# A change to a kernel

A Trainium2 kernel in raw Bass. Each change is traced through the code before it is run; then its result is given, and at the end why.

## The inputs

From the reference program:

~~~python
D_MODEL = 1024
BATCH = 1
SEQ = 256
DEPTH = 1
POOL_WINDOWS = (2, 4, 8, 16)
POOL_WIDTH = D_MODEL // 2
POOL_GROUP = POOL_WIDTH // len(POOL_WINDOWS)
HEAD_DIM = 64
ATTN_GROUPS = ((128, 1), (512, 4), (2048, 16))
HEADS_PER_GROUP = 4
N_HEADS = HEADS_PER_GROUP * len(ATTN_GROUPS)
ATTN_WIDTH = N_HEADS * HEAD_DIM
ATTN_OUT_WIDTH = HEADS_PER_GROUP * HEAD_DIM
ATTN_BLOCK = 128
ROT_DIM = HEAD_DIM // 4
ROPE_THETA = 500000.0
N_BRANCHES = 2
IN_WIDTH = POOL_WIDTH + 3 * ATTN_WIDTH + N_BRANCHES * D_MODEL
N_EXPERTS = 32
TOP_K = 4
D_EXPERT = D_MODEL
SWIGLU_ALPHA = 1.702
SWIGLU_LIMIT = 7.0
MOE_BLOCK = 256
DN_ALPHA = (2.0 * DEPTH) ** 0.25
DN_BETA = (8.0 * DEPTH) ** -0.25
LN_EPS = 1e-5
NEG_INF = -1e30
kernel_name = "hybrid_pool_dilated_attn_moe_deepnorm_adaln"
_drawn_inputs = setup_inputs
def setup_inputs(seed: int = 0) -> dict:
    key = jax.random.key(seed)
    ks = jax.random.split(key, 26)
    nrm = lambda k, shape, s: jax.random.normal(k, shape, jnp.float32) * s
    Dd, L = D_MODEL, DEPTH
    G = len(POOL_WINDOWS)
    x = jax.random.normal(ks[0], (BATCH, SEQ, Dd), jnp.float32)
    c = jax.random.normal(ks[1], (BATCH, Dd), jnp.float32)
    offs = jax.random.randint(ks[2], (BATCH, 1), 0, 4096, jnp.int32)
    positions = (jnp.arange(SEQ, dtype=jnp.int32)[None, :] + offs).astype(jnp.int32)
    return {
        "x": x,
        "c": c,
        "positions": positions,
        "w_ada": nrm(ks[3], (L, Dd, 6 * Dd), 0.1 * Dd ** -0.5),
        "b_ada": nrm(ks[4], (L, 6 * Dd), 0.01),
        "w_in": nrm(ks[5], (L, Dd, IN_WIDTH), Dd ** -0.5),
        "pool_w": nrm(ks[6], (L, G, POOL_GROUP, POOL_GROUP), POOL_GROUP ** -0.5),
        "pool_scale": 1.0 + nrm(ks[7], (L, POOL_WIDTH), 0.1),
        "w_pool_out": nrm(ks[8], (L, POOL_WIDTH, Dd), POOL_WIDTH ** -0.5),
        "w_attn_out": nrm(ks[9], (L, ATTN_OUT_WIDTH, Dd), ATTN_OUT_WIDTH ** -0.5),
        "w_o": nrm(ks[10], (L, Dd, Dd), DN_BETA * Dd ** -0.5),
        "ln1_g": 1.0 + nrm(ks[11], (L, Dd), 0.02),
        "ln1_b": nrm(ks[12], (L, Dd), 0.02),
        "w_router": nrm(ks[13], (L, Dd, N_EXPERTS), Dd ** -0.5),
        "b_router": nrm(ks[14], (L, N_EXPERTS), 0.01),
        "w_gate": nrm(ks[15], (L, N_EXPERTS, Dd, D_EXPERT), Dd ** -0.5),
        "b_gate": nrm(ks[16], (L, N_EXPERTS, D_EXPERT), 0.01),
        "w_up": nrm(ks[17], (L, N_EXPERTS, Dd, D_EXPERT), Dd ** -0.5),
        "b_up": nrm(ks[18], (L, N_EXPERTS, D_EXPERT), 0.01),
        "w_down": nrm(ks[19], (L, N_EXPERTS, D_EXPERT, Dd), DN_BETA * D_EXPERT ** -0.5),
        "b_down": nrm(ks[20], (L, N_EXPERTS, Dd), 0.01),
        "ln2_g": 1.0 + nrm(ks[21], (L, Dd), 0.02),
        "ln2_b": nrm(ks[22], (L, Dd), 0.02),
    }
def setup_inputs(seed=0):
    import zlib
    import numpy as np
    out = dict(_drawn_inputs(seed))
    spreads = {}
    factors = {'b_router': 3.385,
     'b_gate': 22.614,
     'b_up': 33.017,
     'b_down': 8.0,
     'ln2_g': 7.593,
     'ln2_b': 7.795}
    for name, (base, spread) in spreads.items():
        noise = np.random.default_rng([zlib.crc32(name.encode()), seed]).standard_normal(out[name].shape)
        drawn = base * np.exp(spread * noise) if base else spread * noise
        out[name] = __import__('jax').numpy.asarray(drawn.astype(out[name].dtype))
    for name, factor in factors.items():
        out[name] = (out[name] * factor).astype(out[name].dtype)
    return out
~~~

## The kernel

This version passes the check below. Parts that the changes do not touch are left out, as marked.

~~~python
import math
from contextlib import ExitStack
import numpy as np
import concourse.bass as bass
from concourse import mybir
F32 = mybir.dt.float32
BF16 = mybir.dt.bfloat16
I32 = mybir.dt.int32
U32 = mybir.dt.uint32
ALU = mybir.AluOpType
ACT = mybir.ActivationFunctionType
AX = mybir.AxisListType
P = 128
D = 1024
S = 256
NT = S // P
KT = D // P
HALF = 512
# ... lines 19 to 21 left out
HEAD_DIM = 64
GROUPS = ((128, 1), (512, 4), (2048, 16))
NG = len(GROUPS)
HEAD_SLOTS = 4
# ... lines 26 to 29 left out
NE = 32
TOP_K = 4
CAP = 64
# ... lines 33 to 39 left out
SLOTS = 8
# ... lines 41 to 57 left out
C_IDENT, C_TRI = 0, 128
C_RANKS, C_EXPERTS, C_PICK, C_RCNT = 256, 320, 352, 384
C_FREQ, C_EPS, C_DROP1, C_DROP2, C_ONE, C_TURN = 448, 449, 450, 451, 452, 453
N_CONST = 454
SWAP = [(p + ROT_DIM // 2) % ROT_DIM if p < ROT_DIM else p for p in range(32)]
PADDED = NE + 2
# ... lines 64 to 96 left out
def layer_kernel(nc, x, c, positions, w_ada, b_ada, w_in, pool_w, pool_scale, w_pool_out, w_attn_out, w_o,
# ... lines 98 to 100 left out
    with ctx:
        def sb(name, shape, dt=F32):
            return ctx.enter_context(nc.sbuf_tensor(name, shape, dt))
        def sem(name):
            return ctx.enter_context(nc.semaphore(name))
        ring = sb("ring", [P, SLOTS * SLOT])
        const = sb("const", [P, N_CONST])
        x_tok = sb("x_tok", [P, NT, D])
        ln_tok = sb("ln_tok", [P, NT * D])
        feat_region = sb("feat_region", [P, KT * S])
        pool_region = sb("pool_region", [P, 2048])
        gate_region = sb("gate_region", [P, 4096])
        attn_region = sb("attn_region", [P, 704])
        acc_region = sb("acc_region", [P, 1024])
        row_region = sb("row_region", [P, 4096])
# ... lines 116 to 118 left out
        def view(t, start, size, dt=F32, parts=P):
            a = t[0:parts, start:start + size]
            return a if dt is F32 else a.bitcast(dt)
# ... lines 122 to 134 left out
        u2 = xn
# ... lines 136 to 152 left out
        shift2, scale2 = small[:, 86:94], small[:, 94:102]
        stats = small[:, 40:64].rearrange("p (t h s) -> p t h s", t=NT, h=2)
        moments = small[:, 64:68].rearrange("p (t s) -> p t s", t=NT)
        std, rstd = small[:, 68:70], small[:, 70:72]
# ... lines 157 to 164 left out
        top_f = view(attn_region, 96, 16).rearrange("p (t k) -> p t k", t=NT)
        top_e = view(attn_region, 112, 8).rearrange("p (t k) -> p t k", t=NT)
        top_n, top_s, top_r = (view(attn_region, 120 + 2 * k, 2) for k in range(3))
        terms = view(attn_region, 128, NT * TOP_K * NE).rearrange("p (t k e) -> p t k e", t=NT, k=TOP_K)
        weight = view(attn_region, 384, NT * PADDED).rearrange("p (t e) -> p t e", t=NT)
        rank1 = view(attn_region, 452, NT * PADDED).rearrange("p (t e) -> p t e", t=NT)
        chosen = view(attn_region, 520, 32, BF16).rearrange("p (t e) -> p t e", t=NT)
# ... lines 172 to 178 stand in the diff
        h = view(feat_region, 1024, HALF)
# ... lines 180 to 188 stand in the diff
        scaled_ident = view(acc_region, 0, P)
        y_late = x_tok[:, 0, 0:HALF]
        ident = const[:, C_IDENT:C_IDENT + P]
        ranks = const[:, C_RANKS:C_RANKS + CAP]
        one = const[:, C_ONE:C_ONE + 1]
        eps = const[:, C_EPS:C_EPS + 1]
        bank2_3 = ctx.enter_context(nc.psum_tensor("bank2_3", [P, 2 * HALF], F32))
        bank = [bank2_3[:, (b - 2) * HALF:(b - 1) * HALF] if b in (2, 3) else
                ctx.enter_context(nc.psum_tensor(f"bank{b}", [P, HALF], F32)) for b in range(8)]
        T_BANKS = (4, 0, 1)
        G_BANK, U_BANK, Y_BANK, M_BANK = bank[4], bank[5], bank[6], bank[7]
        last_h_banks = (G_BANK[:, 0:S], M_BANK[:, 0:S])
        def slot(s):
            return ring[:, s * SLOT:(s + 1) * SLOT]
        ADA_BANK, COL_BANK = bank[4], bank[5]
        def unit_view(u):
# ... lines 205 to 211 left out
            return s[:, 0:k * D].rearrange("p (k n) -> p k n", k=k)
        def ada1_source(k):
            return w_ada[0][k * P:(k + 1) * P, 0:4 * HALF]
        def unit_source(u):
# ... lines 216 to 218 left out
            elif kind == "in":
                w = w_in[0][:, IN_COLS[j][0]:IN_COLS[j][1]]
            elif kind == "o":
                w = w_o[0][HALF * j:HALF * (j + 1), :]
            else:
                w = (w_attn_out if kind == "attn_out" else w_pool_out)[0]
            return w.rearrange("(k p) n -> p k n", p=P)
        expert_rows = [w[0].rearrange("e k n -> (e k) n") for w in (w_gate, w_up, w_down)]
        def expert_view(m):
# ... lines 228 to 234 stand in the diff
        def feature_cols(k):
            return slice(HALF * (k // 4) + k % 4, HALF * (k // 4 + 1), 4)
        ld_x, ld_c, ld_const, ld_masks = [sem("ld_x0"), sem("ld_x1")], sem("ld_c"), sem("ld_const"), sem("ld_masks")
        ld_b_ada, ld_pos, ld_pool, ld_bias = sem("ld_b_ada"), sem("ld_pos"), sem("ld_pool"), sem("ld_bias")
        ld_ln1, ld_router, ld_b_down, ld_ln2 = sem("ld_ln1"), sem("ld_router"), sem("ld_b_down"), sem("ld_ln2")
        slot_landed = [sem(f"slot{s}_landed") for s in range(SLOTS)]
# ... lines 241 to 259 left out
        first_x_sel_ready = sem("first_x_sel_ready")
# ... lines 261 to 273 left out
        attn_done = sem("attn_done")
        attn_t_ready = sem("attn_t_ready")
        pool_chain = sem("pool_chain")
        pooled = sem("pooled")
# ... lines 278 to 289 stand in the diff
        weight_ready = sem("weight_ready")
        weight_t_done = sem("weight_t_done")
        weight_t_ready = sem("weight_t_ready")
        rank_done = sem("rank_done")
        tri_ready = sem("tri_ready")
        moe_chain = sem("moe_chain")
# ... lines 296 to 302 left out
        extra_landed = [sem("extra0_landed"), sem("extra1_landed")]
        y_cleared = sem("y_cleared")
        scatter_t_cleared = sem("scatter_t_cleared")
# ... lines 306 to 309 left out
        picked = sem("picked")
        scatter_ready = sem("scatter_ready")
        gather_done = sem("gather_done")
# ... lines 313 to 344 left out
        def _(sp):
            for t in range(NT):
                sp.dma_start(x_tok[:, t, :], x[0, t * P:(t + 1) * P, :]).then_inc(ld_x[t], 16)
            def wait_used(u):
                if u[0] == "ada1":
                    sp.wait_ge(ada1_used, 2 * u[1] + 2)
                elif u[0] == "ada":
                    sp.wait_ge(acc_ready, u[1] - 3)
                elif u[0] == "in":
                    sp.wait_ge(job_done, max(n for n, (v, _) in enumerate(jobs) if v == u) + 1)
                elif u[0] == "o":
                    sp.wait_ge(mix_done, 2 * NT)
                else:
                    sp.wait_ge(branch_done, KT // 2)
            for n, u in enumerate(FRONT):
                if n >= FRONT_SLOTS:
                    wait_used(FRONT[n - FRONT_SLOTS])
                if u[0] == "ada1":
                    for q in range(2):
                        k = 2 * u[1] + q
                        sp.dma_start(unit_view(u)[:, q, :], ada1_source(k)).then_inc(ada1_landed[k], 16)
                    continue
                sp.dma_start(unit_view(u), unit_source(u)).then_inc(slot_landed[n % FRONT_SLOTS], 16)
            last_in_slot = {n % FRONT_SLOTS: u for n, u in enumerate(FRONT)}
            for m in range(SLOTS):
                if RING[m] < FRONT_SLOTS:
                    wait_used(last_in_slot[RING[m]])
                else:
                    sp.wait_ge(attn_done, 1)
                sp.dma_start(expert_view(m), expert_source(m // UNITS, m % UNITS)) \
                  .then_inc(slot_landed[RING[m]], 16)
            def source(m):
                return expert_source(m // UNITS, m % UNITS)
            sp.wait_ge(u2_ready, 2 * NT)
# ... lines 379 to 386 stand in the diff
                before = m - EXTRA - SLOTS
                if before == SLOTS:
                    sp.wait_ge(pe_unit_used, SLOTS + 1)
                    for r, w in enumerate((ln2_g, ln2_b)):
                        sp.dma_start(ln_rows[:, r, :], w.to_broadcast([P, D])).then_inc(ld_ln2, 16)
                sp.wait_ge(pe_unit_used, before + 1 if before < SLOTS else before + EXTRA + 1)
                sp.dma_start(expert_view(m - EXTRA), source(m)) \
                  .then_inc(slot_landed[RING[(m - EXTRA) % SLOTS]], 16)
            def load_unit(i, n):
                sp.wait_ge(pe_unit_used, i * (BODY * UNITS) + (n - SLOTS + 1))
                sp.dma_start(expert_view(n - EXTRA), expert_source(i * BODY + n // UNITS, n % UNITS)) \
                  .then_inc(slot_landed[RING[(n - EXTRA) % SLOTS]], 16)
            with sp.Fori(1, TURNS - 1) as i:
# ... lines 400 to 403 left out
            for k in range(UNITS):
                n = (BODY - 1) * UNITS + k
                sp.wait_ge(pe_unit_used, (TURNS - 1) * (BODY * UNITS) + (n - SLOTS + 1))
# ... lines 407 to 410 left out
            sp.wait_ge(most_ready, 1)
            most = sp.value_load(most_i[0:1, :], min_val=0, max_val=S)
            with sp.If(most > CAP):
                with sp.Fori(0, NE) as e:
                    sp.wait_ge(ovf_pe, e * (6 * CHUNKS) + 1)
                    for k in range(UNITS):
                        sp.dma_start(expert_view(k), expert_source(e, k)).then_inc(ovf_landed, 16)
            for t in range(NT):
                for hf in range(2):
                    cols = slice(hf * HALF, (hf + 1) * HALF)
                    sp.wait_ge(out_ready, 2 * t + hf + 1)
                    sp.dma_start(out[0, t * P:(t + 1) * P, cols], x_tok[:, t, cols]).then_inc(out_written, 16)
            sp.wait_ge(out_written, 16 * 2 * NT)
        @block.scalar
        def _(act):
            act.dma_start(c_col, c[0].rearrange("(k p) -> p k", p=P), allow_slow_non_contiguous=True).then_inc(ld_c, 16)
            act.dma_start(const[:, :], const_table).then_inc(ld_const, 16)
# ... lines 428 to 433 left out
            act.dma_start(pos_i, positions.to_broadcast([P, S])).then_inc(ld_pos, 16)
            for t in range(NT):
                act.wait_ge(moments_ready, t + 1)
                nc.scalar.activation(std[:, t:t + 1], moments[:, t, 1:2], ACT.Sqrt, bias=eps).then_inc(std_ready, 1)
            act.wait_ge(ada_cols_ready, 1)
            act.wait_ge(xn_t_done, 1)
            for k in range(KT):
                nc.scalar.activation(u_t[:, k, :], bank[k // 2][:, (k % 2) * S:(k % 2 + 1) * S], ACT.Identity,
                                     bias=shift1[:, k:k + 1], scale=scale1[:, k:k + 1]).then_inc(u_t_ready, 1)
# ... lines 443 to 453 left out
            def row(j):
                act.wait_ge(acc_read, j - 3)
                nc.scalar.activation(gate1_row[:, (j - 4) * HALF:(j - 3) * HALF], bank[5][:, :],
                                     ACT.Copy, bias=1.0).then_inc(row_ready, 1)
            def job(n):
# ... lines 459 to 461 left out
                if n < 6:
                    nc.scalar.activation(qk[:, 2 * n:2 * n + 2, :], pair, ACT.Copy).then_inc(job_read, 1)
                elif n < 8:
                    nc.scalar.activation(v_tok[:, n - 6, 0:HALF], src, ACT.Copy).then_inc(job_read, 1)
                elif n == 8:
                    nc.scalar.activation(v_tok[:, :, HALF:ATTN_WIDTH], pair, ACT.Copy).then_inc(job_read, 1)
                elif n < JOB_GATES:
                    j = 2 * (n - 9)
                    nc.scalar.activation(xp_t[:, j:j + 2, :], pair, ACT.Copy).then_inc(job_read, 1)
# ... lines 471 to 477 left out
                else:
                    for j in range(2):
                        g = 2 * (n - JOB_POOL) + j
                        last = nc.scalar.activation(xp_t[:, g, :], pair[:, j, :], ACT.Copy,
                                                    scale=pool_scale_c[:, g:g + 1])
# ... lines 483 to 496 left out
            for s in range(HEAD_SLOTS):
                for t in range(NT):
                    act.wait_ge(scores_read, 2 * s + t + 1)
                    part = probs[:, 384 * t:384 * t + 384 * (t + 1)]
# ... lines 501 to 507 left out
                if s == HEAD_SLOTS - 1:
                    act.wait_ge(acc_read, 6)
                    nc.scalar.activation(ada2_rows, bank[5][:, :], ACT.Copy).then_inc(ada2_copied, 1)
                job(JOB_GATES + 2 * s + 1)
            act.wait_ge(attn_done, 1)
            nc.scalar.activation(attn_t, bank[3][:, :].rearrange("p (j t) -> p j t", j=2), ACT.Copy) \
# ... lines 514 to 519 left out
            for r, w in enumerate((ln1_g, ln1_b)):
                act.dma_start(ln_rows[:, r, :], w.to_broadcast([P, D])).then_inc(ld_ln1, 16)
            act.wait_ge(y_cleared, 1)
            for hf in range(2):
                act.dma_start(y[hf * CAP:hf * CAP + NE, :], b_down[0][:, hf * HALF:(hf + 1) * HALF]) \
                   .then_inc(ld_b_down, 16)
            def norm_std(t, k):
                act.wait_ge(moments_ready, 2 + 2 * t + k + 1)
                nc.scalar.activation(std[:, t:t + 1], moments[:, t, 1:2], ACT.Sqrt, bias=eps).then_inc(std_ready, 1)
            def u2_t_half(t, b):
                act.wait_ge(u2_t_done, 2 * t + b + 1)
# ... lines 531 to 569 stand in the diff
                rows = slice(hf * CAP, hf * CAP + NE)
# ... lines 571 to 582 stand in the diff
                    nc.scalar.activation(scatter_t[:, j % 2], M_BANK[:, 0:S].rearrange("p (t n) -> p t n", t=NT),
                                         ACT.Copy).then_inc(scatter_t_ready, 1)
                    act.wait_ge(gate_min_ready, i * BODY + (j + 1))
                    nc.scalar.activation(sig, gate_min, ACT.Sigmoid, scale=SWIGLU_ALPHA).then_inc(sig_ready, 1)
                    act.wait_ge(h_t_done, i * BODY + (j + 1))
                    nc.scalar.activation(h_t, G_BANK[:, :].rearrange("p (c n) -> p c n", c=4), ACT.Copy) \
# ... lines 589 to 593 left out
            nc.scalar.activation(scatter_t[:, (NE - 1) % 2], M_BANK[:, 0:S].rearrange("p (t n) -> p t n", t=NT),
                                 ACT.Copy).then_inc(scatter_t_ready, 1)
            act.wait_ge(gate_min_ready, NE)
            nc.scalar.activation(sig, gate_min, ACT.Sigmoid, scale=SWIGLU_ALPHA).then_inc(sig_ready, 1)
            for q in range(2):
                act.wait_ge(last_h_t_done, q + 1)
                nc.scalar.activation(h_t[:, 2 * q:2 * q + 2, :],
                                     last_h_banks[q].rearrange("p (c n) -> p c n", c=2), ACT.Copy) \
# ... lines 602 to 604 left out
            with act.If(most > CAP):
                with act.Fori(0, NE) as e:
                    for n in range(CHUNKS):
# ... lines 608 to 612 left out
                        nc.scalar.activation(scatter_t[:, 0], M_BANK[:, 0:S].rearrange("p (t n) -> p t n", t=NT),
                                             ACT.Copy).then_inc(ovf_act, 1)
                        act.wait_ge(ovf_dve, e * (4 * CHUNKS) + (4 * n + 2))
                        nc.scalar.activation(sig, gate_min, ACT.Sigmoid, scale=SWIGLU_ALPHA).then_inc(ovf_act, 1)
# ... lines 617 to 621 left out
            def final(ins):
                n_final[0] += 1
                ins.then_inc(act_final, 1)
# ... lines 625 to 630 left out
            nc.scalar.activation(std[:, 0:1], moments[:, 0, 1:2], ACT.Sqrt, bias=eps).then_inc(final_std, 1)
            final(nc.scalar.activation(feat_region[:, 0:D], bank2_3[:, :], ACT.Square, bias=neg_mean,
                                       accum_out=squares))
            nc.scalar.activation(std[:, 1:2], squares, ACT.Sqrt, scale=1.0 / D, bias=eps).then_inc(final_std, 1)
        @block.vector
        def _(dve):
            counts = {}
            def step(ins, s=dve_chain):
                counts[s.name] = counts.get(s.name, 0) + 1
                ins.then_inc(s, 1)
                dve.wait_ge(s, counts[s.name])
# ... lines 642 to 649 left out
            def norm(src, dst, t, n_std):
# ... lines 651 to 654 left out
                step(nc.vector.reciprocal(rstd[:, t:t + 1], std[:, t:t + 1]))
                return nc.vector.tensor_scalar(dst[:, t, :], src[:, t, :], moments[:, t, 0:1], rstd[:, t:t + 1],
                                               ALU.subtract, ALU.mult)
            def scaled_norm(t, n_std):
                step(nc.vector.bn_aggr(moments[:, t, :], stats[:, t]), moments_ready)
                step(nc.vector.scalar_tensor_tensor(out=x_tok[:, t, :], in0=x_tok[:, t, :], scalar=moments[:, t, 0:1],
                                                    in1=ln_rows[:, 0, :], op0=ALU.subtract, op1=ALU.mult))
                dve.wait_ge(std_ready, n_std)
                step(nc.vector.reciprocal(rstd[:, t:t + 1], std[:, t:t + 1]))
                for hf in range(2):
                    cols = slice(hf * HALF, (hf + 1) * HALF)
                    step(nc.vector.scalar_tensor_tensor(out=x_tok[:, t, cols], in0=x_tok[:, t, cols],
                                                        scalar=rstd[:, t:t + 1], in1=ln_rows[:, 1, cols],
                                                        op0=ALU.mult, op1=ALU.add))
                    step(nc.vector.bn_stats(stats[:, t, hf, :], x_tok[:, t, cols]))
            def plain_norm(t, n_std):
                step(nc.vector.bn_aggr(moments[:, t, :], stats[:, t]), moments_ready)
                dve.wait_ge(std_ready, n_std)
# ... lines 673 to 680 stand in the diff
            def ada(j):
                if j >= 6:
                    dve.wait_ge(acc_read, j - 5)
                landed(dve, ("ada", j))
                w, acc = unit_view(("ada", j)), ada_acc[:, j % 2, :]
                step(nc.vector.tensor_scalar(acc, ada_bias, ident[:, j:j + 1], None, ALU.mult))
                for k in range(KT):
                    ins = nc.vector.scalar_tensor_tensor(out=acc, in0=w[:, k, :], scalar=c_silu[:, k:k + 1],
                                                         in1=acc, op0=ALU.mult, op1=ALU.add)
                    if k < KT - 1:
                        step(ins)
                ins.then_inc(acc_ready, 1)
# ... lines 693 to 696 left out
            step(nc.vector.tensor_scalar(angle, angle, const[:, C_FREQ:C_FREQ + 1], None, ALU.mult))
# ... lines 698 to 712 left out
            cols = COL_BANK[:, :].rearrange("p (q g r) -> p g q r", q=4, g=4)[:, :, :, 0]
# ... lines 714 to 742 left out
            for s in range(HEAD_SLOTS):
                for t in range(NT):
                    dve.wait_ge(scores_done, 2 * s + t + 1)
                    if t == 0:
                        part = probs[:, 0:384]
# ... lines 748 to 751 left out
                    else:
                        part = probs[:, 384:1152]
# ... lines 754 to 762 left out
                for t in range(NT):
                    part = probs[:, 384 * t:384 * t + 384 * (t + 1)]
# ... lines 765 to 770 left out
            cols = bank[5][:, :].rearrange("p (q g r) -> p g q r", q=4, g=4)[:, :, :, 0]
            step(nc.vector.tensor_copy(shift2.rearrange("p (g q) -> p g q", g=2), cols[:, 0:2]))
            step(nc.vector.tensor_scalar(scale2.rearrange("p (g q) -> p g q", g=2), cols[:, 2:4], 1.0, None, ALU.add))
            step(nc.vector.tensor_tensor(shift_terms, router_w[:, 0:KT, :],
                                         shift2.unsqueeze(2).to_broadcast([P, KT, NE]), ALU.mult))
            step(nc.vector.tensor_reduce(shift_sum, shift_terms.rearrange("p k e -> p e k"), AX.X, ALU.add))
            step(nc.vector.tensor_tensor(shift_sum[0:1, :], shift_sum[0:1, :], b_router_sb, ALU.add))
            step(nc.vector.tensor_tensor(router_w[:, 0:KT, :], router_w[:, 0:KT, :],
                                         scale2.unsqueeze(2).to_broadcast([P, KT, NE]), ALU.mult), router_scaled)
            for n in range(KT // 2):
# ... lines 781 to 786 left out
                step(nc.vector.tensor_tensor(gp, gp, ga, ALU.add), merged)
            step(nc.vector.memset(weight[:, :, NE:PADDED], 0.0), moe_chain)
            step(nc.vector.memset(rank1[:, :, NE:PADDED], 0.0), moe_chain)
            dve.wait_ge(row_ready, 2)
            for t in range(NT):
                for hf in range(2):
# ... lines 793 to 799 stand in the diff
                    step(nc.vector.bn_stats(stats[:, t, hf, :], x_tok[:, t, cols]))
# ... lines 801 to 806 stand in the diff
                step(nc.vector.max(top_v[:, t, :], logits), moe_chain)
# ... lines 808 to 829 stand in the diff
            step(nc.vector.scalar_tensor_tensor(out=rank1[:, :, 0:NE],
                                                in0=Y_BANK[:, 0:NT * NE].rearrange("p (t e) -> p t e", t=NT),
                                                scalar=1.0, in1=chosen_f, op0=ALU.add, op1=ALU.mult), moe_chain)
            def pick_expert(e, b):
                col = rank1[:, :, bass.ds(e, 1)].to_broadcast([P, NT, CAP])
                return nc.vector.tensor_tensor(pick_tok[:, b], ranks.unsqueeze(1).to_broadcast([P, NT, CAP]),
                                               col, ALU.is_equal)
            twice = [P, NT, 2, CAP]
            def scatter_hits(e):
                col = rank1[:, :, bass.ds(e, 1)].unsqueeze(3).to_broadcast(twice)
                return nc.vector.tensor_tensor(scatter, ranks.unsqueeze(1).unsqueeze(1).to_broadcast(twice), col,
                                               ALU.is_equal)
            def scatter_weights(e):
                col = weight[:, :, bass.ds(e, 1)].unsqueeze(3).to_broadcast(twice)
                return nc.vector.tensor_tensor(scatter, scatter, col, ALU.mult)
# ... lines 845 to 852 stand in the diff
            step(nc.vector.tensor_reduce(most_f, rank1[:, :, 0:NE], AX.XY, ALU.max), most_f_ready)
            dve.wait_ge(gate2_ready, 1)
            base = counts[moe_chain.name]
            own = 4
            def expert_steps(i, experts):
                for j in range(experts):
                    def chain(ins, k):
                        ins.then_inc(moe_chain, 1)
                        dve.wait_ge(moe_chain, i * (BODY * own) + (base + j * own + k + 1))
# ... lines 862 to 865 left out
                    pick_expert(i * BODY + (j + 2), j % 2).then_inc(picked, 1)
# ... lines 867 to 874 left out
                    nc.vector.scalar_tensor_tensor(out=h, in0=up_c, scalar=1.0, in1=sig,
                                                   op0=ALU.add, op1=ALU.mult).then_inc(h_ready, 1)
                    dve.wait_ge(gather_done, i * BODY + (j + 2))
# ... lines 878 to 906 left out
            with dve.If(most > CAP):
# ... lines 908 to 912 left out
                nc.vector.memset(x_tok[:, 1, 0:HALF], 0.0).then_inc(ovf_saved, 1)
                dve.wait_ge(ovf_saved, 2 * NT + 1)
                with dve.Fori(0, NE) as e:
                    for n in range(CHUNKS):
                        k = [0]
                        def chain(ins):
                            k[0] += 1
                            ins.then_inc(ovf_chain, 1)
# ... lines 921 to 935 left out
                        nc.vector.scalar_tensor_tensor(out=h, in0=up_c, scalar=1.0, in1=sig,
                                                       op0=ALU.add, op1=ALU.mult).then_inc(ovf_dve, 1)
# ... lines 938 to 942 left out
            def final(ins):
                n_final[0] += 1
                ins.then_inc(final_chain, 1)
# ... lines 946 to 950 left out
            nc.vector.bn_aggr(moments[:, 0, :], stats[:, 0]).then_inc(final_moments, 1)
            dve.wait_ge(final_moments, 1)
            for t in range(NT):
                if t == 1:
                    dve.wait_ge(final_std, 2)
                for hf in range(2):
                    cols = slice(hf * HALF, (hf + 1) * HALF)
# ... lines 958 to 963 left out
                for hf in range(2):
                    cols = slice(hf * HALF, (hf + 1) * HALF)
                    nc.vector.scalar_tensor_tensor(out=x_tok[:, t, cols], in0=x_tok[:, t, cols],
                                                   scalar=rstd[:, t:t + 1], in1=ln_rows[:, 1, cols],
                                                   op0=ALU.mult, op1=ALU.add).then_inc(out_ready, 1)
        @block.gpsimd
        def _(pool):
            count = [0]
            def step(ins):
                count[0] += 1
                ins.then_inc(pool_chain, 1)
                pool.wait_ge(pool_chain, count[0])
# ... lines 976 to 978 left out
            for k in range(PG):
# ... lines 980 to 983 left out
                step(nc.gpsimd.tensor_tensor(dst[:, k:PG, 1 << k:S], src[:, k:PG, 1 << k:S],
                                             src[:, k:PG, 0:S - (1 << k)], ALU.add))
                src = dst
            for g, w in enumerate(POOL_WINDOWS):
                sums = (mixed, pool_tmp)[g % 2]
                rcnt = const[:, C_RCNT + 16 * g:C_RCNT + 16 * g + 16]
                step(nc.gpsimd.tensor_tensor(mixed[:, g, 0:16], sums[:, g, 0:16], rcnt, ALU.mult))
                step(nc.gpsimd.tensor_scalar(mixed[:, g, 16:S], sums[:, g, 16:S], 1.0 / w, None, ALU.mult))
# ... lines 992 to 1003 stand in the diff
            pool.wait_ge(weight_t_ready, 1)
            nc.gpsimd.tensor_tensor(y, y, gate2_halves, ALU.mult).then_inc(y_ready, 1)
            pool.wait_ge(most_f_ready, 1)
# ... lines 1007 to 1010 left out
        def _(pe):
            pe.wait_ge(ld_const, 16)
            for t in range(NT):
                pe.wait_ge(xn_ready, t + 1)
                for k in range(KT):
                    last = nc.tensor.transpose(bank[k // 2][:, (k % 2) * S + t * P:(k % 2) * S + (t + 1) * P],
                                               xn[:, t, k * P:(k + 1) * P], ident)
# ... lines 1018 to 1020 left out
            for g in range(4):
                nc.tensor.matmul(ADA_BANK[32 * g:32 * g + 32, :], ident[0:12, g:g + 1].to_broadcast([12, 32]),
# ... lines 1023 to 1047 left out
            def job(n):
                u, part = jobs[n]
# ... lines 1050 to 1053 left out
                if u[1] in (4, 5):
                    for t in ((part,) if u[1] == 4 else range(NT)):
                        cols = slice(0, HALF) if u[1] == 4 else slice(t * S, (t + 1) * S)
# ... lines 1057 to 1078 left out
            for s in range(HEAD_SLOTS):
# ... lines 1080 to 1099 left out
                for g in range(NG):
                    pe.wait_ge(probs_t_read, NG * s + g + 1)
                    cols = slice((g * HEAD_SLOTS + s) * HEAD_DIM, (g * HEAD_SLOTS + s + 1) * HEAD_DIM)
# ... lines 1103 to 1142 left out
            for t in range(NT):
                for hf in range(2):
# ... lines 1145 to 1152 left out
                                                start=k == 0, stop=k == KT - 1)
                    last.then_inc(mix_done, 1)
            for t in range(NT):
                for k in range(KT):
# ... lines 1157 to 1163 stand in the diff
                    pe.wait_ge(moments_ready, 3)
                    for hf in range(2):
                        pe.wait_ge(acc_ready, 7 + hf)
# ... lines 1167 to 1172 stand in the diff
                    nc.tensor.matmul(bank[4 + t][:, 0:NE], u_t[:, k, t * P:(t + 1) * P], router_w[:, k, :],
                                     start=k == 0, stop=False)
                nc.tensor.matmul(bank[4 + t][:, 0:NE], one.to_broadcast([P, P]), shift_sum,
                                 start=False, stop=True).then_inc(logits_done, 1)
                for n in ((0, 1, 2), (3,))[t]:
# ... lines 1178 to 1182 left out
                    nc.tensor.matmul(bank[n][:, :], scaled_ident, x_tok[:, n // 2, (n % 2) * HALF:(n % 2 + 1) * HALF],
                                     start=True, stop=False).then_inc(seeded, 1)
            pe.wait_ge(weight_ready, 1)
            pe.wait_ge(tri_ready, 1)
            nc.tensor.matmul(Y_BANK[:, 0:NE], tri_bf, chosen[:, 0, :], start=True, stop=True)
            nc.tensor.matmul(Y_BANK[:, NE:2 * NE], one_bf[:, 0:1].to_broadcast([P, P]), chosen[:, 0, :],
# ... lines 1189 to 1206 stand in the diff
                    last = nc.tensor.transpose(M_BANK[:, t * P:(t + 1) * P],
                                               scatter[:, t].rearrange("p c r -> p (c r)"), ident)
                return last
            def stream(dst, lhs, tiles, k0, first, last_one):
                for k in range(4):
                    for hf in range(2):
                        last = nc.tensor.matmul(dst[hf * CAP:(hf + 1) * CAP, :], lhs(k0 + k),
                                                tiles[k][:, hf * HALF:(hf + 1) * HALF],
                                                start=first and k == 0, stop=last_one and k == 3)
                return last
            def add_bias(dst, b, which, stop=True):
                for hf in range(2):
                    last = nc.tensor.matmul(dst[hf * CAP:(hf + 1) * CAP, :], pick_bias[:, b, :],
# ... lines 1220 to 1224 left out
            def hidden_t(kt):
                return h_t[:, kt % 4, (kt // 4) * CAP:(kt // 4 + 1) * CAP]
            def transpose_hidden():
                for k in range(4):
                    last = nc.tensor.transpose(G_BANK[:, k * P:(k + 1) * P], h[:, feature_cols(k)], ident)
                return last
            def combine(t, b, values, stop, done=None):
                for hf in range(2):
                    rows = slice(hf * CAP, (hf + 1) * CAP)
                    last = nc.tensor.matmul(bank[2 * t + hf][:, :], scatter_t[rows, b, t, :], values[rows, :],
                                            start=False, stop=stop)
                    if done is not None:
# ... lines 1237 to 1244 stand in the diff
                    b = j % 2
                    def unit_landed(k):
                        n = n0 + k
                        if first and SLOTS <= n < SLOTS + EXTRA:
                            pe.wait_ge(extra_landed[n - SLOTS], 32)
                            return
                        m = n if first and n < SLOTS else n - EXTRA
                        s = RING[m % SLOTS]
                        pe.wait_ge(slot_landed[s], i * (16 * BODY * UNITS // SLOTS) + 16 * (FILLS[s] + m // SLOTS + 1))
                    def tiles(k):
                        n = n0 + k
                        if first and SLOTS <= n < SLOTS + EXTRA:
                            return extra_tiles[n - SLOTS]
                        return ring_tiles(n if first and n < SLOTS else n - EXTRA)
                    def gathered(kt):
                        if first and j == 0:
                            pe.wait_ge(first_x_sel_ready, kt + 1)
                        return x_sel[:, kt, :]
                    if not first or j > 0:
                        pe.wait_ge(x_sel_ready, i * BODY + j)
# ... lines 1265 to 1270 stand in the diff
                    for k in range(2):
                        unit_landed(2 + k)
                        stream(U_BANK, lambda kt: x_sel[:, kt, :], tiles(2 + k), 4 * k, k == 0, False) \
                            .then_inc(pe_unit_used, 1)
                    add_bias(U_BANK, b, 1).then_inc(up_done, 1)
                    pe.wait_ge(scatter_t_ready, i * BODY + (j + 1))
                    pe.wait_ge(picked, i * BODY + (j + 2))
                    gather(1 - b).then_inc(gather_done, 1)
# ... lines 1279 to 1334 left out
            with pe.If(most > CAP):
# ... lines 1336 to 1340 left out
                with pe.Fori(0, NE) as e:
                    pe.wait_ge(ovf_landed, e * (16 * UNITS) + 16 * UNITS)
                    for n in range(CHUNKS):
# ... lines 1344 to 1357 left out
                        add_bias(U_BANK, 0, 1).then_inc(ovf_pe, 1)
# ... lines 1359 to 1387 left out
~~~

## The check

Each version is built for the chip and then run in the instruction-level simulator with its race detector on. The run must end, and the outputs must be finite and agree with the reference within bounds. A version can fail by a data race, a semaphore race, a deadlock, NaN or inf, wrong values, a read of memory that it has not written, or a refusal by the build. The simulator fills memory that was never written with NaN and refuses most reads of bytes that still belong to an earlier tile.

## Change 1, to the kernel above

~~~diff
--- before.py
+++ after.py
@@ -172,7 +172,6 @@
         b_router_sb, shift_sum = router_w[0:1, KT, :], router_w[:, KT + 1, :]
         tri_bf = view(attn_region, 584, 64, BF16)
         chosen_f = terms[:, :, 0, :]
-        u2_parts = view(gate_region, 0, 3072, BF16).rearrange("p (m t n) -> p m t n", m=3, t=NT)
         y = view(gate_region, 3072, HALF)
         gate_min = view(gate_region, 3584, HALF)
         x_sel = view(feat_region, 0, HALF).rearrange("p (k r) -> p k r", k=KT)
@@ -180,9 +179,10 @@
         h_t = view(feat_region, 1536, HALF).rearrange("p (c n) -> p c n", c=4)
         sig = view(acc_region, 0, HALF)
         up_c = view(acc_region, 512, HALF)
-        scatter_t = view(ln_tok, 0, 512).rearrange("p (b t n) -> p b t n", b=2, t=NT)
+        scatter_t = view(gate_region, 0, 512).rearrange("p (b t n) -> p b t n", b=2, t=NT)
+        spare_tile = view(gate_region, D, D)
         scatter = view(row_region, 0, NT * P).rearrange("p (t c r) -> p t c r", t=NT, c=2)
-        pick_tok = view(row_region, 384, 128, BF16).rearrange("p (b t r) -> p b t r", b=2, t=NT)
+        pick_tok = view(row_region, 256, 256).rearrange("p (b t r) -> p b t r", b=2, t=NT)
         gate2_halves = view(row_region, 512, HALF)
         pick_bias = view(attn_region, 0, 64, BF16, parts=96).rearrange("p (b r) -> p b r", b=2)
         late_rank = view(attn_region, 648, 2).rearrange("p (t r) -> p t r", t=NT)
@@ -228,7 +228,7 @@
             return slot(RING[m % SLOTS]).rearrange("p (k n) -> p k n", k=4)
         late_rows = row_region[:, D:4 * D].rearrange("p (k n) -> p k n", k=3)
         extra_tiles = [[ln_rows[:, 0, :], ln_rows[:, 1, :], x_tok[:, 0, :], x_tok[:, 1, :]],
-                       [late_rows[:, 0, :], late_rows[:, 1, :], late_rows[:, 2, :], ln_tok[:, D:2 * D]]]
+                       [late_rows[:, 0, :], late_rows[:, 1, :], late_rows[:, 2, :], spare_tile]]
         def expert_source(expert, k):
             rows = expert_rows[k // 2][bass.ds(expert * D + HALF * (k % 2), HALF), :]
             return rows.rearrange("(p k) n -> p k n", k=4)
@@ -278,12 +278,10 @@
         branch_done = sem("branch_done")
         merged = sem("merged")
         mix_done = sem("mix_done")
+        mix_read = sem("mix_read")
         u2_ready = sem("u2_ready")
         u2_t_done = sem("u2_t_done")
         u2_t_ready = sem("u2_t_ready")
-        part_ready = sem("part_ready")
-        rest_ready = sem("rest_ready")
-        rest_dve_ready = sem("rest_dve_ready")
         logits_done = sem("logits_done")
         top_ready = sem("top_ready")
         top_exp_ready = sem("top_exp_ready")
@@ -379,8 +377,8 @@
             sp.dma_start(ln_rows, source(SLOTS)[:, 0:2, :]).then_inc(extra_landed[0], 16)
             sp.wait_ge(gate2_ready, 1)
             sp.dma_start(late_rows, source(SLOTS + 1)[:, 0:3, :]).then_inc(extra_landed[1], 16)
-            sp.wait_ge(part_ready, 3 * NT)
-            sp.dma_start(ln_tok[:, D:2 * D], source(SLOTS + 1)[:, 3, :]).then_inc(extra_landed[1], 16)
+            sp.wait_ge(mix_done, 2 * NT)
+            sp.dma_start(spare_tile, source(SLOTS + 1)[:, 3, :]).then_inc(extra_landed[1], 16)
             sp.wait_ge(seeded, 2 * NT)
             sp.dma_start(x_tok[:, :, :], source(SLOTS)[:, 2:4, :]).then_inc(extra_landed[0], 16)
             for m in range(SLOTS + EXTRA, BODY * UNITS):
@@ -531,39 +529,31 @@
                 nc.scalar.activation(u_t[:, 4 * b:4 * b + 4, t * P:(t + 1) * P],
                                      bank[6 + b][:, :].rearrange("p (k t) -> p k t", k=4),
                                      ACT.Copy).then_inc(u2_t_ready, 1)
-            def part(t, m):
-                if (t, m) == (1, 1):
-                    act.wait_ge(rest_dve_ready, 1)
-                elif m > 0:
-                    act.wait_ge(rest_ready, (1, 2, 0, 3)[2 * t + m - 1])
-                nc.scalar.activation(u2_parts[:, m, t, :], u2[:, t, :], ACT.Copy).then_inc(part_ready, 1)
             def top_exp(t):
                 act.wait_ge(top_ready, t + 1)
                 nc.scalar.activation(top_e[:, t, :], top_v[:, t, 0:TOP_K], ACT.Exp, bias=top_n[:, t:t + 1],
                                      accum_out=top_s[:, t:t + 1]).then_inc(top_exp_ready, 1)
+            nc.scalar.activation(tri_bf, const[:, C_TRI:C_TRI + P], ACT.Copy).then_inc(tri_ready, 1)
             norm_std(0, 0)
             norm_std(0, 1)
-            norm_std(1, 0)
-            act.wait_ge(mix_done, 2 * NT)
             for b in range(2):
                 u2_t_half(0, b)
-            part(0, 0)
+            norm_std(1, 0)
             act.wait_ge(acc_read, 8)
             nc.scalar.activation(gate2_halves, bank[2][:, :], ACT.Copy, bias=1.0).then_inc(gate2_ready, 1)
             nc.scalar.activation(scaled_ident, ident, ACT.Copy, scale=DN_ALPHA).then_inc(scaled_ready, 1)
             norm_std(1, 1)
-            nc.scalar.activation(tri_bf, const[:, C_TRI:C_TRI + P], ACT.Copy).then_inc(tri_ready, 1)
             nc.scalar.activation(small[:, 102:103], eps, ACT.Exp)
-            part(0, 1)
-            act.wait_ge(u2_ready, 2 * NT)
-            part(1, 0)
+            u2_t_half(1, 0)
             top_exp(0)
-            for b in range(2):
-                u2_t_half(1, b)
-            part(1, 1)
+            u2_t_half(1, 1)
             top_exp(1)
-            part(0, 2)
-            part(1, 2)
+            def select_tile(k):
+                return nc.scalar.activation(x_sel[:, k, :], M_BANK[:, k * CAP:(k + 1) * CAP], ACT.Identity,
+                                            bias=shift2[:, k:k + 1], scale=scale2[:, k:k + 1])
+            act.wait_ge(gather_done, 1)
+            for k in range(KT):
+                select_tile(k).then_inc(first_x_sel_ready, 1)
             act.wait_ge(weight_t_done, 1)
             act.wait_ge(scatter_t_cleared, 1)
             for hf in range(2):
@@ -571,12 +561,6 @@
                 last = nc.scalar.activation(scatter_t[rows, 1],
                                             U_BANK[rows, 0:S].rearrange("p (t n) -> p t n", t=NT), ACT.Copy)
             last.then_inc(weight_t_ready, 1)
-            def select_tile(k):
-                return nc.scalar.activation(x_sel[:, k, :], M_BANK[:, k * CAP:(k + 1) * CAP], ACT.Identity,
-                                            bias=shift2[:, k:k + 1], scale=scale2[:, k:k + 1])
-            act.wait_ge(gather_done, 1)
-            for k in range(KT):
-                select_tile(k).then_inc(first_x_sel_ready, 1)
             def expert_copies(i, experts):
                 for j in range(experts):
                     act.wait_ge(scatter_t_done, i * BODY + (j + 1))
@@ -673,8 +657,10 @@
                 step(nc.vector.reciprocal(rstd[:, t:t + 1], std[:, t:t + 1]))
                 for hf in range(2):
                     cols = slice(hf * HALF, (hf + 1) * HALF)
-                    step(nc.vector.tensor_scalar(u2[:, t, cols], x_tok[:, t, cols], moments[:, t, 0:1],
-                                                 rstd[:, t:t + 1], ALU.subtract, ALU.mult), u2_ready)
+                    step(nc.vector.tensor_scalar(u2[:, t, cols].rearrange("p (q a) -> p q a", q=4),
+                                                 x_tok[:, t, cols].rearrange("p (a q) -> p q a", q=4),
+                                                 moments[:, t, 0:1], rstd[:, t:t + 1], ALU.subtract, ALU.mult),
+                         u2_ready)
             for t in range(NT):
                 dve.wait_ge(ld_x[t], 16)
                 norm(x_tok, xn, t, t + 1).then_inc(xn_ready, 1)
@@ -793,7 +779,7 @@
                     cols = slice(hf * HALF, (hf + 1) * HALF)
                     dve.wait_ge(mix_done, 2 * t + hf + 1)
                     step(nc.vector.tensor_tensor(xn[:, t, cols], bank[2 + 2 * t + hf][:, :], gate1_row[:, cols],
-                                                 ALU.mult))
+                                                 ALU.mult), mix_read)
                     step(nc.vector.scalar_tensor_tensor(out=x_tok[:, t, cols], in0=x_tok[:, t, cols],
                                                         scalar=DN_ALPHA, in1=xn[:, t, cols],
                                                         op0=ALU.mult, op1=ALU.add))
@@ -801,6 +787,7 @@
                 dve.wait_ge(ld_ln1, 32)
                 scaled_norm(t, 2 + 2 * t + 1)
                 plain_norm(t, 2 + 2 * t + 2)
+            experts = const[:, C_EXPERTS:C_EXPERTS + NE].unsqueeze(1).to_broadcast([P, TOP_K, NE])
             for t in range(NT):
                 dve.wait_ge(logits_done, t + 1)
                 logits = bank[4 + t][:, 0:NE]
@@ -808,22 +795,17 @@
                 step(nc.vector.tensor_scalar(top_n[:, t:t + 1], top_v[:, t, 0:1], -1.0, None, ALU.mult), top_ready)
                 step(nc.vector.max_index(top_i[:, t, :], top_v[:, t, :], logits), moe_chain)
                 step(nc.vector.tensor_copy(top_f[:, t, :], top_i[:, t, :]), moe_chain)
-                dve.wait_ge(top_exp_ready, t + 1)
-                step(nc.vector.reciprocal(top_r[:, t:t + 1], top_s[:, t:t + 1]), moe_chain)
-                step(nc.vector.tensor_scalar(top_e[:, t, :], top_e[:, t, :], top_r[:, t:t + 1], None, ALU.mult),
-                     moe_chain)
-                for k in range(TOP_K):
-                    ins = nc.vector.tensor_scalar(terms[:, t, k, :], const[:, C_EXPERTS:C_EXPERTS + NE],
-                                                  top_f[:, t, k:k + 1], top_e[:, t, k:k + 1],
-                                                  ALU.is_equal, ALU.mult)
-                step(ins, moe_chain)
-                step(nc.vector.tensor_reduce(weight[:, t, 0:NE], terms[:, t].rearrange("p k e -> p e k"),
-                                             AX.X, ALU.add), moe_chain)
-                if t == 0:
-                    dve.wait_ge(part_ready, 3)
-                    dve.wait_ge(u2_t_done, 2 * NT)
-                    nc.vector.tensor_tensor(u2[:, 1, :], u2[:, 1, :], u2_parts[:, 0, 1, :], ALU.subtract) \
-                      .then_inc(rest_dve_ready, 1)
+                step(nc.vector.tensor_tensor(terms[:, t], experts,
+                                             top_f[:, t, 0:TOP_K].unsqueeze(2).to_broadcast([P, TOP_K, NE]),
+                                             ALU.is_equal), moe_chain)
+            dve.wait_ge(top_exp_ready, NT)
+            step(nc.vector.reciprocal(top_r, top_s), moe_chain)
+            step(nc.vector.tensor_tensor(top_e, top_e, top_r.unsqueeze(2).to_broadcast([P, NT, TOP_K]), ALU.mult),
+                 moe_chain)
+            step(nc.vector.tensor_tensor(terms, terms, top_e.unsqueeze(3).to_broadcast([P, NT, TOP_K, NE]), ALU.mult),
+                 moe_chain)
+            step(nc.vector.tensor_reduce(weight[:, :, 0:NE], terms.rearrange("p t k e -> p t e k"), AX.X, ALU.add),
+                 moe_chain)
             step(nc.vector.tensor_scalar(chosen, weight[:, :, 0:NE], 0.0, None, ALU.is_gt), weight_ready)
             step(nc.vector.tensor_scalar(chosen_f, weight[:, :, 0:NE], 0.0, None, ALU.is_gt), moe_chain)
             dve.wait_ge(rank_done, 1)
@@ -845,8 +827,8 @@
             def pick_biases(e, b):
                 col = const[0:96, C_PICK:C_PICK + NE + 1][:, bass.ds(e, 1)].to_broadcast([96, CAP])
                 return nc.vector.tensor_scalar(pick_bias[:, b, :], col, 1.0, None, ALU.mult)
+            pick_expert(0, 0).then_inc(picked, 1)
             pick_biases(0, 0)
-            pick_expert(0, 0).then_inc(picked, 1)
             pick_expert(1, 1).then_inc(picked, 1)
             step(scatter_hits(0), moe_chain)
             scatter_weights(0).then_inc(scatter_ready, 1)
@@ -992,12 +974,7 @@
             nc.gpsimd.tensor_tensor(mixed, mixed, xp_t, ALU.subtract).then_inc(pooled, 1)
             pool.wait_ge(merged, KT // 2)
             nc.gpsimd.memset(y, 0.0).then_inc(y_cleared, 1)
-            for t, m, parts in ((0, 0, 1), (0, 1, 2), (1, 1, 4)):
-                pool.wait_ge(part_ready, parts)
-                pool.wait_ge(u2_t_done, 2 * (t + 1))
-                nc.gpsimd.tensor_tensor(u2[:, t, :], u2[:, t, :], u2_parts[:, m, t, :], ALU.subtract) \
-                  .then_inc(rest_ready, 1)
-            pool.wait_ge(part_ready, 3 * NT)
+            pool.wait_ge(mix_done, 2 * NT)
             nc.gpsimd.memset(scatter_t[:, 1], 0.0).then_inc(scatter_t_cleared, 1)
             pool.wait_ge(ld_b_down, 32)
             pool.wait_ge(gate2_ready, 1)
@@ -1157,7 +1134,7 @@
                     if k % 4 == 0:
                         pe.wait_ge(u2_ready, 2 * t + k // 4 + 1)
                     last = nc.tensor.transpose(bank[6 + k // 4][:, (k % 4) * P:(k % 4 + 1) * P],
-                                               u2[:, t, feature_cols(k)], ident)
+                                               u2[:, t, k * P:(k + 1) * P], ident)
                     if k % 4 == 3:
                         last.then_inc(u2_t_done, 1)
                 if t == 0:
@@ -1167,6 +1144,7 @@
                         last = nc.tensor.matmul(bank[2][hf * CAP:(hf + 1) * CAP, :], one.to_broadcast([P, CAP]),
                                                 ada_acc[:, hf, :], start=True, stop=True)
                         last.then_inc(acc_read, 1)
+                pe.wait_ge(mix_read, 3 + t)
                 for k in range(KT):
                     if k % 4 == 0:
                         pe.wait_ge(u2_t_ready, 2 * t + k // 4 + 1)
@@ -1189,18 +1167,11 @@
                              start=True, stop=False)
             nc.tensor.matmul(Y_BANK[:, NE:2 * NE], tri_bf, chosen[:, 1, :], start=False, stop=True) \
               .then_inc(rank_done, 1)
-            for t in range(NT):
-                for hf in range(2):
-                    last = nc.tensor.matmul(U_BANK[hf * CAP:hf * CAP + NE, t * P:(t + 1) * P],
-                                            weight[:, t, 0:NE], ident, start=True, stop=True)
-            last.then_inc(weight_t_done, 1)
             def gather(b):
                 for k in range(KT):
                     for t in range(NT):
-                        for m in range(3):
-                            last = nc.tensor.matmul(M_BANK[:, k * CAP:(k + 1) * CAP],
-                                                    u2_parts[:, m, t, feature_cols(k)], pick_tok[:, b, t, :],
-                                                    start=(t, m) == (0, 0), stop=(t, m) == (NT - 1, 2))
+                        last = nc.tensor.matmul(M_BANK[:, k * CAP:(k + 1) * CAP], u2[:, t, k * P:(k + 1) * P],
+                                                pick_tok[:, b, t, :], start=t == 0, stop=t == NT - 1)
                 return last
             def transpose_scatter():
                 for t in range(NT):
@@ -1237,8 +1208,12 @@
                         last.then_inc(done, 1)
                 return last
             pe.wait_ge(picked, 1)
-            pe.wait_ge(part_ready, 3 * NT)
             gather(0).then_inc(gather_done, 1)
+            for t in range(NT):
+                for hf in range(2):
+                    last = nc.tensor.matmul(U_BANK[hf * CAP:hf * CAP + NE, t * P:(t + 1) * P],
+                                            weight[:, t, 0:NE], ident, start=True, stop=True)
+            last.then_inc(weight_t_done, 1)
             def turn(i, first, experts=BODY):
                 for j in range(experts):
                     n0 = UNITS * j
@@ -1265,6 +1240,8 @@
                     for k in range(2):
                         unit_landed(k)
                         stream(G_BANK, gathered, tiles(k), 4 * k, k == 0, False).then_inc(pe_unit_used, 1)
+                    if first and j == 0:
+                        pe.wait_ge(picked, 2)
                     add_bias(G_BANK, b, 0).then_inc(gate_done, 1)
                     pe.wait_ge(scatter_ready, i * BODY + (j + 1))
                     transpose_scatter().then_inc(scatter_t_done, 1)
~~~

### Trace

1. The diff, in order.
   - `u2_parts` (three bf16 parts in `gate_region` 0..3072) goes.
   - `scatter_t` moves from `ln_tok` to `gate_region` 0..512. `spare_tile` is `gate_region` 1024..2048. `pick_tok` becomes fp32 at `row_region` 256..512.
   - `extra_tiles[1][3]` becomes `spare_tile`.
   - Semaphore `mix_read` is added; `part_ready`, `rest_ready` and `rest_dve_ready` are removed.
   - SP loads `spare_tile` after `mix_done`.
   - ACT: parts removed, `tri_bf` earlier, `u2_t_half` reordered, the `mix_done` wait dropped, and `select_tile` placed before the copy of the transposed weights.
   - DVE: `u2` is written permuted, the mix step signals `mix_read`, the top-k arithmetic is batched, and `pick_expert(0, 0)` precedes `pick_biases(0, 0)`.
   - Pool: the subtractions go; the clear of `scatter_t[:, 1]` waits on `mix_done`.
   - PE: contiguous transposes, a `mix_read` wait, a two-matmul fp32 gather, weight transposes into `U_BANK` after `gather(0)`, and a wait for `picked` 2.

2. Does the permutation match? The write gives `u2[hf*512 + q*128 + a] = x_tok[hf*512 + 4a + q]`. Block k = 4hf+q is then columns hf*512+q, step 4, which is `feature_cols(k)`. For k=0 that is 0,4,..,508; for k=5 it is 513,517,..; for k=7 it is 515,..,1023. Each half still gives one `u2_ready`, and blocks 0..3 need only the first. Closed.

3. The gather: is the accumulation right? For each k the t=0 matmul has start and the t=1 matmul follows at once into the same 64 columns; 8*64 = 512 fp32 fill one bank. The start of k+1 clears bits over the bank but not data (the Trainium skill, PSUM page), and group k has already ended. Both operands are fp32. `pick_tok` needs 2*2*64 = 256 words and ends at 512, where `gate2_halves` begins; `scatter` ends at 256. Closed.

4. Are the new places in `gate_region` free? The old `u2_parts` covered 0..3072 and its first write waited for `mix_done` 4. Now SP does `sp.wait_ge(mix_done, 2 * NT)` before `spare_tile`, and Pool does the same before `memset(scatter_t[:, 1], 0.0)`. `scatter_t[:, 0]` is written by ACT only after `scatter_t_done`, later still on PE. `extra_landed[1]` gets 16+16 and is waited at 32. Closed on the printed lines; the definition of `xn` is left out.

5. `mix_read`: DVE increments in the order (0,0)=1, (0,1)=2, (1,0)=3, (1,1)=4. The last two read banks 4 and 5. PE waits `mix_read, 3 + t` before logits in `bank[4+t]`: 3 for bank 4, 4 for bank 5. The values match. For deadlock: the four mixes precede the transposes on PE, and DVE reaches mix (1,0) after `std_ready` 4, which ACT gives by `norm_std(0,1)` before any wait on `u2_t_done`. `norm_std(1,0)` needs `moments_ready` 5, which follows mix (1,1). No cycle.

6. Dropping ACT's `mix_done` wait: `u2_t_half(0, b)` waits `u2_t_done`, set by PE transposes issued after every mix. The skill's TensorE page states that matmuls complete in program order, so the mixes are over. The early `tri_bf` write follows `act.wait_ge(y_cleared, 1)`, which follows `merged` 4 on Pool, hence the end of the attention branch work. Closed.

7. Batched top-k: `terms[:, t]` is [128,4,32] against broadcasts of the same shape. `terms * top_e` is [128,2,4,32], three free dimensions, as `scatter_hits` already has. `top_s` has both columns after `top_exp_ready` 2. `top_exp(1)` needs `top_ready` 2, which DVE gives before that wait. The reduction runs over k into [128,2,32]. `base` is read from `counts`, so the changed number of `moe_chain` steps follows. Closed.

8. `pick_biases(0, 0)` now comes after `picked` 1. PE's first `add_bias` reads `pick_bias[:, 0]` after the added `pe.wait_ge(picked, 2)`, whose increment sits on the next DVE instruction, `pick_expert(1, 1)`. DVE is strict FIFO. The second `add_bias` follows it on PE. Closed.

9. `U_BANK` (bank 5) now. Writers: the logits of t=1, then the weight transposes, then expert 0's up stream. The logits were read by DVE before `weight_ready`, on which PE waits. The transposes end in `last.then_inc(weight_t_done, 1)`, and ACT reads them with
   `nc.scalar.activation(scatter_t[rows, 1], U_BANK[rows, 0:S]..., ACT.Copy)`.
   What keeps the up stream from overwriting the bank during that read?
   Before the change ACT made this copy before the `select_tile` loop. PE's gate stream waits `pe.wait_ge(first_x_sel_ready, kt + 1)` up to 8, so every PE write after it came after the copy. After the change ACT's order is: wait `gather_done`, eight `select_tile` with `first_x_sel_ready` 1..8, wait `weight_t_done`, wait `scatter_t_cleared`, then the two `U_BANK` reads. `first_x_sel_ready` 8 no longer says anything about the reads.

10. The other waits on PE between the gate stream and the up stream, for i=0, j=0:
   - `picked` 2: DVE, after `rank_done`; no wait on ACT's copy.
   - `scatter_ready` 1: DVE, after `scatter_hits(0)` and `scatter_weights(0)`; printed DVE lines there wait for nothing from ACT's copy.
   - `unit_landed(0..3)`: for n = 0..3 these are ring slots that SP filled in its `for m in range(SLOTS)` loop, on `wait_used` or `attn_done`.
   - `transpose_scatter` has no wait.
   Then `stream(U_BANK, ...)` writes `U_BANK[0:64]` and `[64:128]`, all 512 columns, with start on k=0. `weight_t_ready`, the first signal after the copy, is waited on by Pool in the printed code; `scatter_t_ready` is waited only after the up stream. The tail of `add_bias` (five lines, up to `hidden_t`) is left out and untouched; the old code needed no wait of this kind there.
   So ACT's read of rows 0..31 and 64..95, columns 0..255, and PE's write of the same bytes have no order.

11. Does timing save it? After `first_x_sel_ready` 8, ACT needs two copies of 256 columns, while PE needs the last gate matmuls, the bias matmuls and two transposes. ACT likely finishes earlier in the run, so values may be right, but that is not an order. If Pool's clear came late, the overlap would be real. The skill's PSUM page has bank × quadrant accesses by two engines as a collision that software must prevent by semaphores.

12. `M_BANK`, for contrast: `transpose_scatter` overwrites it after PE has waited for `first_x_sel_ready` 8, so the select reads are over. ACT's write of `scatter_t[:, 1]` is ordered after Pool's clear by `scatter_t_cleared`. Pool's `y` product waits for `weight_t_ready`, later than before but reachable, since ACT's copy depends on PE work issued ahead of the turn.

13. Weighing: permutation, gather, storage, `mix_read`, top-k and pick ordering close. The one open fault is the `U_BANK` read in ACT against expert 0's up stream, unordered because the copy moved behind `select_tile`. No build refusal and no deadlock precede it. The forecast is a data race reported on bank 5, unless the detector judges by simulated time alone.

Verdict before the run: it fails with a data race (chance of passing: 20 in 100).

### Result

The version failed with a data race.

~~~text
PsumBankConflict: PSUM bank conflict (core 0): PE WRITE(bank5) and the earlier Activation READ(bank5) both use PSUM bank 5, partitions 0-31, and nothing orders them: the earlier instruction is Activation instruction #103 and engine PE is only synchronized with Activation instructions through #102.
Prior Instruction I-607 : ACT Activation wait:S[scatter_t_cleared]>=1 out=[dt.float32@gate_region_set+256:[[4096, 32], [1, 256]]] in=[dt.float32@bank5_set:[[512, 32], [1, 256]], 0, 1, 0] func=ActivationFunctionType.Copy 
Current Instruction I-2635 :  PE Matmult wait:S[slot2_landed]>=64 out=[dt.float32@bank5_set:[[512, 64], [1, 512]]] in=[dt.float32@ring_set+8192:[[32768, 128], [1, 512]], dt.float32@feat_region_set:[[2048, 128], [1, 64]]] start_tensor_calc=True stop_tensor_calc=False tile_size=(128, 64) tile_position=(0, 0) 
~~~

## Trying a fix

Steps 9 and 10 found this fault. Activation #103 is the first `U_BANK` copy, behind `select_tile`; PE is synchronized only through #102 when expert 0's up stream overwrites bank 5. The repair needs PE to wait for `weight_t_ready` before that stream, which keeps the new ACT order.

~~~diff
--- before.py
+++ after.py
@@ -1246,4 +1246,6 @@
                     pe.wait_ge(scatter_ready, i * BODY + (j + 1))
                     transpose_scatter().then_inc(scatter_t_done, 1)
+                    if first and j == 0:
+                        pe.wait_ge(weight_t_ready, 1)
                     for k in range(2):
                         unit_landed(2 + k)
~~~

`weight_t_ready` is raised by the second copy, so both reads of bank 5 precede the up stream. No cycle is visible: ACT needs `gather_done` and `weight_t_done`, both issued earlier on PE, and `scatter_t_cleared`, for which Pool needs `mix_done`. The count is 1 and occurs once. The remaining risk is a second fault that the first hid, likely in left-out uses of `gate_region` or `xn`; passing is the likelier outcome. Chance of passing: 82 in 100.

The patched version passed the check.

The run confirms that the added wait orders both `U_BANK` reads before the up stream, and no other fault appeared; the patched version was not run on a chip. It cures the fault and keeps every part of the change. It gives up only the overlap of those reads with expert 0's up stream. The wait could also stand before `transpose_scatter()`, giving up more overlap; that was not run.

## Why change 1 failed

The deciding rule is on the PSUM page of the Trainium skill: two engines that share a bank and quadrant need a semaphore between them. Before the change, `first_x_sel_ready` gave that order, because ACT made the copy ahead of the `select_tile` loop. A chip does not arbitrate; if the two accesses overlap, it raises `PSUM_COLLISION` and the read can return wrong data. Whether they would overlap on a chip was not tested.

The trace in hindsight. The forecast was right, by the real cause. Steps 9 and 10 decided it, and they hold. The message settles step 11's doubt and step 13's "unless the detector judges by simulated time alone": it objects because nothing orders the pair. Step 10 relied on the left-out tail of `add_bias`; the message confirms that no wait there reached the copy. Step 4 left the definition of `xn` open; that the patched version passed supports that closure in the simulator. No second fault was named.

To carry over. When a copy out of a PSUM bank is moved behind the instructions whose semaphore the next writer of that bank waits for, recheck which increment, now after the copy, that writer still waits on.
